# A change to a kernel

A Trainium2 kernel in raw Bass. Each change is traced through the code before it is run; then its result is given, and at the end why.

## The inputs

From the reference program:

~~~python
D_MODEL = 1024
BATCH = 1
SEQ = 512
DEPTH = 2
GRID_W = 64
CTX_LEN = 256
ATTN_HEADS = 4
ATTN_HEAD_DIM = 64
ATTN_V_DIM = 2 * ATTN_HEAD_DIM
ATTN_WIDTH = ATTN_HEADS * ATTN_V_DIM
QK_WIDTH = ATTN_HEADS * 2 * ATTN_HEAD_DIM
POOL_WINDOWS = (2, 4, 8, 16)
POOL_WIDTH = D_MODEL // 4
POOL_GROUP = POOL_WIDTH // len(POOL_WINDOWS)
CONV_WIDTH = D_MODEL // 4
CONV_KERNEL = 31
CONV_PAD = CONV_KERNEL // 2
MIX_WIDTH = ATTN_WIDTH + POOL_WIDTH + CONV_WIDTH
IN_WIDTH = 2 * QK_WIDTH + ATTN_WIDTH + POOL_WIDTH + 2 * CONV_WIDTH
SPLITS = (QK_WIDTH, 2 * QK_WIDTH, 2 * QK_WIDTH + ATTN_WIDTH,
          2 * QK_WIDTH + ATTN_WIDTH + POOL_WIDTH,
          2 * QK_WIDTH + ATTN_WIDTH + POOL_WIDTH + CONV_WIDTH)
FFN_HIDDEN = ((8 * D_MODEL + 3 * 256 - 1) // (3 * 256)) * 256
ROPE_THETA = 10000.0
EPS = 1e-6
BLOCK_Q = 128
DEPTH_2 = 1
V_HEAD_DIM = 128
QK_NOPE_DIM = 128
QK_ROPE_DIM = 64
Q_LORA_RANK = 256
KV_LORA_RANK = 256
MLA_HEADS = D_MODEL // (2 * V_HEAD_DIM)
def setup_inputs(seed=0):
    out = dict(first_inputs(seed))
    for name, value in second_inputs(seed + 1).items():
        if name != "x":
            out[name + "_2"] = value
    return out
def setup_inputs(seed=0):
    import zlib
    import numpy as np
    out = dict(_drawn_inputs(seed))
    spreads = {}
    factors = {'b_mod': 3.061,
     'norm1_g': 8.0,
     'q_norm_g': 8.0,
     'k_norm_g': 8.0,
     'lambda_q1': 6.71,
     'lambda_k1': 8.0,
     'lambda_q2': 27.064,
     'lambda_k2': 2.846,
     'subln_g': 46.277,
     'pool_scale': 8.0,
     'conv_dw_b': 64.0,
     'conv_ln_g': 64.0,
     'conv_ln_b': 64.0,
     'norm2_g': 6.446,
     'ctx_2': 6.376,
     'c_ctx_2': 2.701,
     'b_mod_2': 2.929,
     'g_norm_mix_2': 4.187,
     'g_norm_ffn_2': 16.298,
     'g_q_norm_2': 24.841,
     'w_uq_2': 3.503,
     'g_kv_norm_2': 24.499,
     'lb_fwd_2': 8.0,
     'lb_bwd_2': 8.0,
     'g_hgrn_norm_2': 44.445}
    for name, (base, spread) in spreads.items():
        noise = np.random.default_rng([zlib.crc32(name.encode()), seed]).standard_normal(out[name].shape)
        drawn = base * np.exp(spread * noise) if base else spread * noise
        out[name] = __import__('jax').numpy.asarray(drawn.astype(out[name].dtype))
    for name, factor in factors.items():
        out[name] = (out[name] * factor).astype(out[name].dtype)
    return out
~~~

## The kernel

This version passes the check below. Parts that the changes do not touch are left out, as marked.

~~~python
import math
from contextlib import ExitStack
import numpy as np
import concourse.bass as bass
from concourse import mybir
F32 = mybir.dt.float32
F32R = mybir.dt.float32r
I32 = mybir.dt.int32
ALU = mybir.AluOpType
ACT = mybir.ActivationFunctionType
AXX = mybir.AxisListType.X
P = 128
D = 1024
KD = D // P
# ... lines 15 to 32 left out
CHUNK = 64
# ... lines 34 to 40 left out
C_ID, C_ONE, C_BLK, C_SWA, C_SWB, C_MF, C_MB, C_INVI, C_INVE, C_EPS, C_N = (
    0, 128, 256, 384, 512, 640, 768, 896, 898, 930, 932)
def constants():
# ... lines 44 to 53 left out
    for t in range(2):
        for half in range(2):
            w = WINDOWS[2 * t + half]
            rows = slice(64 * half, 64 * half + 64)
# ... lines 58 to 87 left out
def program(nc, a, out, layers=3):
# ... lines 89 to 91 left out
    for l in range(3):
        base_in.append(n)
        base_out.append(n + n_in[l])
        base_ffn.append(n + n_in[l] + 4)
# ... lines 96 to 100 left out
    for l in range(3):
        us = []
        for h in range(HEADS):
            if l == 2:
                us += [dict(h=h, q=q * P, i=q, last=q == 3, k0=0, nk=TOK, g0=0, gw=LAT) for q in range(4)]
                continue
            us += [dict(h=h, q=q * P, i=q % 2, last=q % 2 == 1, k0=0, nk=TOK, g0=q // 2 * 2 * P, gw=2 * P)
                   for q in range(4)]
            if l == 0:
                us += [dict(h=h, q=LAT + q * P, i=q, last=q == 1, k0=LAT, nk=CTX, g0=LAT, gw=CTX) for q in range(2)]
        units.append(us)
# ... lines 112 to 114 left out
    pv_base = [0, 12, 20]
    mods_first = [(0, j) for j in range(8)]
    blocks_of_ffn = sum(GROUPS) + 4 * len(GROUPS)
    pair_in_block, pair_order = {}, []
    def place(pairs, blocks):
        for m, n in zip(pairs, blocks):
            pair_in_block[n] = m
            pair_order.append(m)
    place([(0, 4), (0, 5), (0, 6)], [base_in[0] + b for b in (1, 5, 7)])
    PAIR_ATT = (0, 7)
    pair_order.append(PAIR_ATT)
    place([(0, 8), (0, 9)], [base_out[0] + b for b in (0, 2)])
    place([(0, 10), (0, 11)], [base_ffn[0] + b for b in (1, 3)])
    if layers > 1:
        place([(1, p) for p in range(12)], [base_ffn[0] + 6 + 5 * p // 2 for p in range(12)])
# ... lines 130 to 140 stand in the diff
    b_mod = [a["b_mod"][0], a["b_mod"][1], a["b_mod_2"][0]]
    w_in = [a["w_in"][0], a["w_in"][1], a["w_in_2"][0]]
    w_out = [a["w_out"][0], a["w_out"][1], a["w_out_2"][0]]
    w_gate = [a["w_ffn_in"][0][:, 0:HID], a["w_ffn_in"][1][:, 0:HID], a["w_gate_2"][0]]
    w_up = [a["w_ffn_in"][0][:, HID:2 * HID], a["w_ffn_in"][1][:, HID:2 * HID], a["w_up_2"][0]]
    w_down = [a["w_ffn_out"][0], a["w_ffn_out"][1], a["w_down_2"][0]]
    def in_pieces(l, b):
        if l < 2:
            if b < 2:
                return [(1792 + 128 * b, 128), (2048 + 128 * b, 128)]
            if b < 4:
                return [(1536 + 128 * (b - 2), 128)]
            return [(256 * (b - 4), 256)]
        return LAST_IN[b]
    def in_width(l, b):
        return sum(w for _, w in in_pieces(l, b))
    ctx = ExitStack()
    with ctx:
# ... lines 159 to 167 left out
        cond = sb("cond", [P, 2, KD, 2])
# ... lines 169 to 174 left out
        mod_bias = sb("mod_bias", [P, 2, 256])
# ... lines 176 to 186 left out
        mod_w = sb("mod_w", [P, 2, 2048])
# ... lines 188 to 223 left out
        first_w = [mod_w[:, 0, :], mod_w[:, 1, :], mod_w0[:, 0, :], mod_w0[:, 1, :]]
# ... lines 225 to 233 left out
        with ExitStack() as s:
            qk = sb("qk", [P, 8, TOK], F32, s)
            v_nat = sb("v_nat", [P, TOK // P, 512], F32, s)
# ... lines 237 to 248 left out
        mod_flat = mod_w[:, :, :].rearrange("p s n -> p (s n)")
# ... lines 250 to 256 left out
        ctx2_in = mod_w[:, 0, :].rearrange("p (t d) -> p t d", d=D)
        w_ukv = mod_w[:, 0, :].rearrange("p (k n) -> p k n", k=2)
        o_mla = mod_w[:, 1, :].rearrange("p (h t) -> p h t", h=HEADS)
# ... lines 260 to 275 left out
        g_q1 = [mod_bias[:, :, :], spare_x(1)]
# ... lines 277 to 287 left out
        ps = ctx.enter_context(nc.psum_tensor("ps", [P, 4096], F32))
        ident = const[:, C_ID:C_ID + P]
        ones = const[:, C_ONE:C_ONE + P]
# ... lines 291 to 297 left out
        mod_landed = sem("mod_landed")
        mod_sum, mod_copied, mod_cols = sem("mod_sum"), sem("mod_copied"), sem("mod_cols")
        mod_saved, mod_mul, bias_clear, att_pair = sem("mod_saved"), sem("mod_mul"), sem("bias_clear"), sem("att_pair")
# ... lines 301 to 307 left out
        p_sq, p_ss, p_std, p_inv, p_spread, p_turned, p_swap, p_rot, p_done = (
            sem("p_sq"), sem("p_ss"), sem("p_std"), sem("p_inv"), sem("p_spread"), sem("p_turned"),
            [sem("p_swap0"), sem("p_swap1")], sem("p_rot"), sem("p_done"))
        at_s, at_max, at_exp, at_a = sem("at_s"), sem("at_max"), sem("at_exp"), sem("at_a")
        at_t, at_copied, at_pv, at_saved = sem("at_t"), sem("at_copied"), sem("at_pv"), sem("at_saved")
# ... lines 313 to 340 left out
        def ffn_blocks(l):
            b, g0 = base_ffn[l], 0
            for g in GROUPS:
                yield b, b + g, g0, g
                b += g + 4
                g0 += g
        def mod_part(ring, part, both):
            if part and both:
                return mod_ctx[:, ring, :]
            return mod_w[:, ring, 0:256]
# ... lines 351 to 356 left out
        def pair_out(copy, m, at):
            l, p = m
            if pair_both(m):
# ... lines 360 to 362 left out
            ins.then_inc(mod_saved, 2)
        def turned_pair(n):
            m = pair_in_block.get(n)
            return m is not None and (base_ffn[0] <= n < base_in[1] and not pair_both(m) or base_ffn[1] <= n)
        def turn_columns(n, ring, i):
            return 2048 * (n % 2) + 1024 * ring + (768 if n < base_in[1] else 512) + P * i
        def pair_save(copy, n):
            if turned_pair(n):
                (l, p), first = pair_in_block[n], turn_columns(n, 0, 0) % 1024
                chains = 2 if pair_both((l, p)) else 1
# ... lines 373 to 375 left out
                for ring in range(2):
                    ins = nc.vector.tensor_reduce(to[:, ring, :, :], frm[:, ring, :, :, :], AXX, ALU.add)
                ins.then_inc(mod_saved, 2)
            elif n in pair_in_block:
# ... lines 380 to 382 left out
        qk_ring = [qk_sq[:, :, :]] * 3 + [v_nat[:, 0:3, :].rearrange("p a b -> p (a b)").rearrange("p (s t) -> p s t", t=TOK)]
# ... lines 384 to 391 left out
        def f_base(l, g0):
            return l * (HID // P) + g0
# ... lines 394 to 398 left out
        def _(sp):
# ... lines 400 to 408 left out
            def load_pair(m):
                l, p = m
                i = pair_at[m]
                if i == 0:
                    sp.wait_ge(mod_sum, len(mods_first))
                else:
                    sp.wait_ge(mod_saved, pairs_saved(pair_order[i - 1]))
                for ring in range(2):
                    cols = slice(512 * p + 256 * ring, 512 * p + 256 * ring + 256)
                    sp.dma_start(mod_w[:, ring, :].rearrange("p (k n) -> p k n", n=256),
                                 w_mod[l][:, cols].rearrange("(k p) n -> p k n", p=P)).then_inc(mod_landed, 16)
                cols = slice(512 * p, 512 * p + 512)
                sp.dma_start(mod_bias[0:1, :, :], b_mod[l][cols].rearrange("(o s n) -> o s n", o=1, s=2)
                             ).then_inc(mod_landed, 16)
            load_after = {}
            for q, m in zip(pair_order[:-1], pair_order[1:]):
                blocks = [n for n, pair in pair_in_block.items() if pair == q]
                if blocks:
                    load_after.setdefault(blocks[0] + 3, []).append(m)
            load_after.setdefault(base_in[0] + 3, []).append(pair_order[0])
            load_after[base_in[0] + 7] = load_after.pop(base_in[0] + 8)
            after = pair_order[pair_at[PAIR_ATT] + 1]
# ... lines 431 to 439 left out
            def load_swap(l, j):
# ... lines 441 to 444 left out
                for odd in range(2):
                    sp.dma_start(qk_swap[odd:P:2, j % 2, :, :], qk[1 - odd:P:2, 2 * j:2 * j + 2, 0:LAT]
# ... lines 447 to 464 left out
            def load_cols(n, s, weights, cols, k):
                sp.wait_ge(lo_ready, n - 1)
                to = raw[:, s, 0:k * 256].rearrange("p (k n) -> p k n", n=256)
                src = weights[:, cols].rearrange("(k p) n -> p k n", p=P)
# ... lines 469 to 480 left out
            for l in range(layers):
# ... lines 482 to 500 left out
                for b in range(4):
                    load_cols(base_out[l] + b, b % 2, w_out[l], slice(256 * b, 256 * b + 256), KD)
# ... lines 503 to 518 left out
                for b_up, b_down, g0, g in ffn_blocks(l):
                    for i in range(g):
# ... lines 521 to 524 left out
                        cols = slice((g0 + i) * P, (g0 + i) * P + P)
                        for half, weights in ((0, w_gate[l]), (128, w_up[l])):
                            sp.dma_start(to[:, :, half:half + 128],
                                         weights[:, cols].rearrange("(k p) n -> p k n", p=P)
                                         ).then_inc(w_landed[s], 16)
                        load_pairs_after(n)
                    for b in range(4):
                        load_cols(b_down + b, b % 2, w_down[l][g0 * P:(g0 + g) * P, :], slice(256 * b, 256 * b + 256), g)
# ... lines 533 to 537 left out
        mix_f = v_nat[:, 0:3, :].rearrange("p a b -> p (a b)").rearrange("p (s t) -> p s t", t=TOK)
        c_square = v_nat[:, 3:6, :].rearrange("p a b -> p (a b)").rearrange("p (s t) -> p s t", t=TOK)
        MIX_ORDER = [4, 5, 0, 1, 2, 3, 6, 7]
        SUM_AT, SUM_C = 3072, 3584
        def token_columns(pe, at, square, tiles, first, last):
            for j in range(tiles):
                ins = pe.matmul(ps[:, at + j:at + j + 1], square[:, P * j:P * j + P], ones[:, 0:1],
# ... lines 545 to 558 left out
        def pv_number(l, u):
            return pv_base[l] + sum(v["last"] for v in units[l][:u])
# ... lines 561 to 566 left out
        def attention_pe(pe, l, scores, values):
# ... lines 568 to 592 left out
            def times_v(u):
# ... lines 594 to 597 left out
                if j > pv_base[l]:
                    pe.wait_ge(at_saved, j)
                gw = us[u]["gw"]
                for k in range(nk):
                    ins = pe.matmul(ps[:, PV_AT:PV_AT + gw], values(us[u]["k0"] // P + k, us[u]["h"]), probs_t[:, k, 0:gw],
# ... lines 603 to 618 left out
        def attention_act(act, l, output, saved=None):
# ... lines 620 to 629 left out
            def copy_turned(u, step):
# ... lines 631 to 633 left out
                if us[u]["i"] == 0 and step == 0 and pv_number(l, u) > pv_base[l]:
# ... lines 635 to 639 left out
            def save(u):
                if us[u]["last"]:
                    act.wait_ge(at_pv, pv_number(l, u) + 1)
                    act.activation(output(us[u]), ps[:, PV_AT:PV_AT + us[u]["gw"]], ACT.Copy).then_inc(at_saved, 1)
                    if saved and (u + 1 == len(us) or us[u + 1]["h"] != us[u]["h"]):
                        act.wait_ge(at_saved, pv_number(l, u) + 1)
                        saved(us[u]["h"])
# ... lines 647 to 691 left out
            q = [(0, LAT)] + ([(LAT, TOK)] if l == 0 else [])
            if h < 3 and l == 0:
                q = [(0, TOK)]
            return [(q_hi(h, a, b), h, a, b) for a, b in q] + [(k_hi(h, 0, TOK), 4 + h, 0, TOK)]
        def hi_number(l, h):
            return sum(len(hi_parts(m, g)) for m in range(2) for g in range(HEADS) if (m, g) < (l, h))
        def split_heads_hi(act, l, h):
            act.wait_ge(p_done, 4 * l + h + 1)
            for to, tile, a, b in hi_parts(l, h):
                act.activation(to, qk[:, tile, a:b], ACT.Copy).then_inc(s_hi, 1)
        def split_heads_lo(dve, l, h):
            n = hi_number(l, h)
            for i, (hi, tile, a, b) in enumerate(hi_parts(l, h)):
                dve.wait_ge(s_hi, n + i + 1)
                ins = dve.tensor_tensor(qk_lo[:, tile, a:b], qk[:, tile, a:b], hi.bitcast(F32), ALU.subtract)
# ... lines 707 to 713 stand in the diff
                h, q0 = v["h"], v["q"]
                if u == 0 or us[u - 1]["h"] != h:
                    pe.wait_ge(s_lo, 4 * l + h + 1)
                if u >= 2:
                    pe.wait_ge(at_exp, comp_base[l] + 2 * u - 2)
                def product(c, j, k0, k1):
                    rows = slice(DH * c, DH * c + DH)
                    q = (qk_lo[:, h, q0:q0 + P] if j == 1 else q_hi(h, q0, q0 + P))[rows, :]
                    k = (qk_lo[:, 4 + h, k0:k1] if j == 2 else k_hi(h, k0, k1))[rows, :]
                    at = double_at(u, v, c) + k0 - v["k0"]
                    return pe.matmul(ps[:, at:at + k1 - k0], q, k, start=(j == 0), stop=(j == 2))
                if v["nk"] == TOK:
                    for j in range(3):
                        ins = product(0, j, 512, TOK)
                    ins.then_inc(at_tail, 1)
# ... lines 729 to 739 left out
            def turn(u):
# ... lines 741 to 743 left out
                for step, (first, end) in enumerate(turn_steps(us[u])):
                    if step and pv_number(l, u):
                        pe.wait_ge(at_saved, pv_number(l, u))
                    for k in range(first, end):
                        at = TURN_AT + P * k
                        ins = pe.transpose(ps[:, at:at + P], probs[:, u % 2, 0, P * k:P * k + P], ident)
                    ins.then_inc(at_t, 1)
            def times_v(u):
                if not us[u]["last"]:
                    return
                j, nk = pv_number(l, u), us[u]["nk"] // P
                pe.wait_ge(at_copied, turn_number(l, u + 1))
                if j:
                    pe.wait_ge(at_saved, j)
                for k in range(nk):
                    ins = pe.matmul(ps[:, PV2_AT:PV2_AT + 256], values(us[u]["k0"] // P + k, us[u]["h"]),
                                    probs_t[:, k, 256 * (j % 2):256 * (j % 2) + 256], start=(k == 0), stop=(k == nk - 1))
# ... lines 761 to 766 stand in the diff
                if u:
# ... lines 768 to 774 stand in the diff
                act.wait_ge(at_max, comp_base[l] + 2 * u + 2)
                if u >= 2:
                    act.wait_ge(at_t, turn_number(l, u - 1))
                col = tok_all[l] // P * v["h"] + v["q"] // P
                for c, total in ((0, sums[:, col:col + 1]), (1, small[:, u % 2, 3:4])):
                    at = double_at(u, v, c)
                    act.activation(probs[:, u % 2, c, 0:v["nk"]], ps[:, at:at + v["nk"]], ACT.Exp,
                                   bias=small[:, u % 2, c:c + 1], accum_out=total,
                                   scale=qk_root[:, v["h"], v["q"] // P, c:c + 1]).then_inc(at_exp, 1)
            def copy_turned(u):
                j, i = pv_number(l, u), us[u]["i"]
                if i == 0 and j >= 2:
                    act.wait_ge(at_pv, j - 1)
                to = 256 * (j % 2) + P * i
                for step, (first, end) in enumerate(turn_steps(us[u])):
                    act.wait_ge(at_t, turn_number(l, u) + step + 1)
                    act.activation(probs_t[:, first:end, to:to + P],
                                   ps[:, TURN_AT + P * first:TURN_AT + P * end].rearrange("p (k q) -> p k q", q=P), ACT.Copy
                                   ).then_inc(at_copied, 1)
            def save(u):
                if us[u]["last"]:
                    act.wait_ge(at_pv, pv_number(l, u) + 1)
                    act.activation(output(us[u]), ps[:, PV2_AT:PV2_AT + 256], ACT.Copy).then_inc(at_saved, 1)
                    if u + 1 == len(us) or us[u + 1]["h"] != us[u]["h"]:
                        act.wait_ge(at_saved, pv_number(l, u) + 1)
                        saved(us[u]["h"])
            act.wait_ge(p_turned, 4 * l + 4)
            split_heads_hi(act, l, 1)
            exponentials(0)
            for u in range(len(us)):
                if u + 1 < len(us):
# ... lines 806 to 811 stand in the diff
            save(len(us) - 1)
        def double_dve(dve, l, link, background):
            us = units[l]
            def top(u):
                v = us[u]
                dve.wait_ge(at_s, comp_base[l] + 2 * u + 2)
                at, tops = double_at(u, v, 0), small[:, u % 2, 0:2]
                apart = double_at(u, v, 1) - at
                link(dve.tensor_reduce(tops, ps[:, at:at + 2 * apart].rearrange("p (c k) -> p c k", c=2)[:, :, 0:v["nk"]],
                                       AXX, ALU.max, negate=True))
                dve.tensor_tensor(tops, tops, qk_root[:, v["h"], v["q"] // P, :], ALU.mult).then_inc(at_max, 2)
            def combine(u):
                nk, v = us[u]["nk"], us[u]
                e0, e1, sm = probs[:, u % 2, 0, 0:nk], probs[:, u % 2, 1, 0:nk], small[:, u % 2, :]
                col = tok_all[l] // P * v["h"] + v["q"] // P
# ... lines 827 to 850 left out
        def block_floats(n):
            for l in range(3):
# ... lines 853 to 856 left out
                for b_up, b_down, g0, g in ffn_blocks(l):
# ... lines 858 to 880 left out
        def last_layer_pe(pe, products, block_ready, views):
# ... lines 882 to 944 left out
            def chunks(e):
# ... lines 946 to 951 left out
                for c in ORDER[d][:-1]:
                    rows = slice(CHUNK * (c % 2), CHUNK * (c % 2) + CHUNK)
# ... lines 954 to 986 left out
            for b in range(4, 10):
# ... lines 988 to 990 left out
                elif LAST_PIECES[b] == 3:
# ... lines 992 to 1012 left out
            for j in range(2):
                for k in range(2):
                    cols = w_uq[:, k, 512 + P * j:512 + P * j + P]
                    ins = pe.matmul(ps[:, ROPE_AT[j]:ROPE_AT[j] + LAT], cols, cq[:, k, :], start=(k == 0), stop=(k == 1))
# ... lines 1017 to 1028 left out
            for h in range(HEADS):
                if h < 2:
                    pe.wait_ge(l_turned, h + 1)
                elif h == 2:
# ... lines 1033 to 1039 left out
            for t in range(TOK // P):
                pe.wait_ge(l_taken, 7 + t)
                for k in range(2):
                    cols = w_ukv[:, k, :].rearrange("p (h n) -> p h n", n=256)[:, :, P:256]
                    ins = pe.matmul(ps[:, 1024 * (t % 4):1024 * (t % 4) + 512], ckv[:, k, P * t:P * t + P], cols,
# ... lines 1045 to 1047 left out
            def scores(u, c):
                half = slice(64 * (u["h"] % 2), 64 * (u["h"] % 2) + 64)
                return [(q_nope[:, u["h"], u["q"]:u["q"] + P], lambda k0, kw: k_nope[:, u["h"], k0:k0 + kw]),
                        (q_rope[half, u["h"] // 2, u["q"]:u["q"] + P], lambda k0, kw: kpe[half, k0:k0 + kw])]
            attention_pe(pe, 2, scores, lambda kt, h: v_l[:, kt, h * P:h * P + P])
# ... lines 1053 to 1060 left out
        def last_layer_act(act, next_hi, split_hi):
            act.wait_ge(lb_diff, 1)
            act.activation(lb[:, :, 0, :], lb[:, :, 1, :], ACT.Sigmoid).then_inc(lb_ready, 1)
            def evacuate(b, i):
# ... lines 1065 to 1078 left out
                elif b in (2, 6):
                    ins = act.activation(hq[:, h + i, :], frm, ACT.Copy)
                elif b in (3, 7):
                    ins = act.activation(v_h[:, 2 * i:2 * i + 2, 128 * h:128 * h + 256], two, ACT.Copy)
                elif b == B_CQ:
                    act.activation(l_square[0][:, i, :], frm, ACT.Square).then_inc(l_sq, 1)
                    ins = act.activation(cq[:, i, :], frm, ACT.Copy, scale=col_a[:, A_GQ + i:A_GQ + i + 1])
                elif b == B_CKV:
# ... lines 1087 to 1094 left out
                elif b == B_KPE:
# ... lines 1096 to 1177 left out
            act.wait_ge(at_saved, pv_base[2] + 4)
# ... lines 1179 to 1188 left out
        def last_layer_dve(dve, link):
# ... lines 1190 to 1233 left out
            def mask_scores(e):
# ... lines 1235 to 1238 left out
                for hf in range(2):
                    rows, cols = slice(CHUNK * hf, CHUNK * hf + CHUNK), slice(CHUNK * hf, CHUNK * hf + CHUNK)
                    at = (C_MF, C_MB)[d] + CHUNK * hf
                    mask = const[rows, at:at + CHUNK].bitcast(I32).unsqueeze(1).to_broadcast([CHUNK, 4, CHUNK])
                    ins = dve.copy_predicated(g_masked[rows, d, :].rearrange("p (t s) -> p t s", s=P)[:, :, cols], mask,
# ... lines 1244 to 1313 left out
        def _(pool):
# ... lines 1315 to 1345 left out
            pool.memset(mod_bias[:, :, :], 0.0).then_inc(bias_clear, 1)
            pool.memset(pool_wt[:, :, :], 0.0).then_inc(pad_ready, 1)
            for l in range(layers):
# ... lines 1349 to 1358 left out
                if l == 2:
# ... lines 1360 to 1362 left out
                    pool.wait_ge(mod_saved, pairs_saved(pair_order[-1]))
# ... lines 1364 to 1384 left out
                if l < 2:
# ... lines 1386 to 1393 left out
                    add(win_s, u_pool, slice(0, 2), 1, W, -1, 0)
                    add(win_t, win_s, slice(0, 2), 2, W - 1, -1, 1)
                    add(win_s, win_t, 1, 4, W - 3, -2, 2)
                    add(win_t, win_s, 1, 8, W - 7, -4, 4)
                    for first, length in ((POOL_LAT, LAT), (POOL_CTX, CTX))[:len(parts[l])]:
                        for buf, rows in ((win_s, slice(0, 64)), (win_t, slice(64, 128))):
# ... lines 1400 to 1406 left out
                for b_up, b_down, g0, g in ffn_blocks(l):
# ... lines 1408 to 1412 left out
        def _(act):
# ... lines 1414 to 1494 left out
            for k, (lat, cx) in enumerate(((A_C, A_CC), (A_C2, A_CC2))):
                for c, r in enumerate((lat, cx)):
                    act.activation(cond[:, k, :, c], col_a[:, r:r + KD], ACT.Silu).then_inc(cond_ready, 1)
            act.wait_ge(lam_sum, 1)
            act.activation(lam_exp[:, :], ps[:, 3072:3076], ACT.Exp).then_inc(lam_e, 1)
            for l in range(layers):
# ... lines 1501 to 1510 left out
                else:
# ... lines 1512 to 1529 left out
                    for b in range(10):
# ... lines 1531 to 1542 left out
                        elif b < 4:
# ... lines 1544 to 1547 left out
                        elif b < 8:
# ... lines 1549 to 1551 left out
                            elif l:
# ... lines 1553 to 1558 left out
                            for t0, tw in pieces:
                                ins = act.activation(qk[:, 2 * j:2 * j + 2, t0:t0 + tw], both_tiles(at, t0), ACT.Copy, scale=gain)
                        else:
                            act.wait_ge(p_ss, 4 * l + 4)
                            ins = act.activation(v_nat[:, :, 256 * (b - 8):256 * (b - 7)],
                                                 ps[:, at:at + 1536].rearrange("p (t n) -> p t n", n=256), ACT.Copy)
                        ins.then_inc(psum_free[n % 2], 1)
                        if b == 7:
                            roots(3)
                            spread_root(4)
                            spread_root(5)
                        if b == 8:
                            spread_root(6)
                            act.wait_ge(p_rot, 4 * l + 4)
                            split_heads_hi(act, l, 0)
# ... lines 1574 to 1583 stand in the diff
                        act.activation(h_hi[:, 4 + t, 0:T], ps[:, 1024 * (t + 1):1024 * (t + 1) + T], ACT.Copy,
                                       scale=col_a[:, A_PS + 2 * l + t:A_PS + 2 * l + t + 1]).then_inc(m_hi, 1)
                    act.wait_ge(m_arg, l + 1)
                    act.activation(n_root[:, 0:HEADS * tiles], n_root[:, 0:HEADS * tiles], ACT.Sqrt, scale=1.0 / P
                                   ).then_inc(m_std, 1)
                    for t in range(2):
                        act.wait_ge(c_yc, 2 * l + t + 1)
                        for t0, tw in parts[l]:
                            at = t0 + (PAD if t0 else 0)
                            ins = act.activation(c_square[:, t, t0:t0 + tw], conv_acc[:, t, at:at + tw], ACT.Square)
                        ins.then_inc(c_sq, 1)
                    act.wait_ge(m_inv, l + 1)
                    for h in range(HEADS):
                        spread(act, qk[:, 4 + h, 0:T], n_root[:, tiles * h:tiles * (h + 1)], tiles).then_inc(m_spread, 1)
                    act.wait_ge(c_ss, l + 1)
# ... lines 1599 to 1620 left out
                for b_up, b_down, g0, g in ffn_blocks(l):
                    for i in range(g):
                        n = b_up + i
                        s, f = n % 2, f_base(l, g0) + i
# ... lines 1625 to 1629 left out
                    if g0 + g < HID // P:
# ... lines 1631 to 1641 left out
        def _(dve):
# ... lines 1643 to 1647 left out
            def first_mods():
                for i in range(len(mods_first) + 1):
# ... lines 1650 to 1654 left out
                    if i:
                        dve.wait_ge(mod_cols, i)
                        at = FIRST_AT[(i - 1) % 3] + 256
                        dve.tensor_copy(modc[:, 0, 2 * (i - 1):2 * i, :], ps[:, at:at + 4].rearrange("p (e c) -> p e c", c=2)
                                        ).then_inc(mod_saved, 1)
# ... lines 1660 to 1669 left out
            def norm(ni, gain, mods_needed):
                T = norm_tokens(ni)
                l, which = ni // 2, ni % 2
                if ni < 6:
                    dve.wait_ge(mod_saved, mods_needed)
# ... lines 1675 to 1707 left out
            def pair_steps(m, lo, hi):
                i, both = pair_at[m], pair_both(m)
                chains, base = (2 if both else 1), pair_ops[i]
                if lo == 0:
                    dve.wait_ge(mod_landed, 48 * (i + 1))
                for step in range(lo, hi):
                    part = 1 - step % 2 if both else 0
                    tile = step // chains
                    w, to = mod_w[:, :, 256 * tile:256 * tile + 256], mod_part(slice(0, 2), part, both)
                    by = cond[:, m[0] // 2, tile, part:part + 1]
                    if step >= chains:
                        dve.wait_ge(mod_mul, base + step - chains + 1)
                    elif step:
                        dve.wait_ge(mod_mul, base + step)
                    ins = dve.scalar_tensor_tensor(to, w, by, to if step >= chains else mod_bias[:, :, :], ALU.mult, ALU.add)
                    ins.then_inc(mod_mul, 1)
            def pair_all(m):
                pair_steps(m, 0, 2 * KD if pair_both(m) else KD)
            def pair_halves(n):
                if n in pair_in_block:
                    m = pair_in_block[n]
                    pair_steps(m, KD if pair_both(m) else KD // 2, 2 * KD if pair_both(m) else KD)
                if n + 1 in pair_in_block:
                    m = pair_in_block[n + 1]
                    pair_steps(m, 0, KD if pair_both(m) else KD // 2)
# ... lines 1733 to 1773 left out
            for l in range(layers):
                T = tok_all[l]
                norm(2 * l, (A_N1, A_N1 + 8, A_GM)[l], len(mods_first) if l == 0 else pairs_saved((l, 11)))
                if l == 2:
                    last_layer_dve(dve, link)
                else:
# ... lines 1780 to 1791 left out
                    def rotate(j):
                        dve.wait_ge(p_swap[j % 2], 32 * (2 * l + j // 2 + 1))
                        other, tiles = qk_swap[:, j % 2, :, :], qk[:, 2 * j:2 * j + 2, 0:LAT]
                        dve.tensor_tensor(other, other, rot[:, 1:2, 0:LAT].to_broadcast([P, 2, LAT]), ALU.mult)
                        link(dve.tensor_tensor(tiles, tiles, rot[:, 0:1, 0:LAT].to_broadcast([P, 2, LAT]), ALU.mult))
                        dve.tensor_tensor(tiles, tiles, other, ALU.add).then_inc(p_rot, 1)
                    def finish_k(i):
                        dve.wait_ge(p_turned, 4 * l + i - 3)
                        dve.wait_ge(p_rot, 4 * l + i // 2 + 1)
                        n = base_in[l] + 4 + i // 2
                        dve.wait_ge(psum_free[n % 2], n // 2 + 1)
                        dve.tensor_tensor(qk[:, i, :], qk[:, i, :], ps[:, 3072:3072 + TOK], ALU.mult).then_inc(p_done, 1)
                    dve.wait_ge(rot_in, 16)
                    for t in range(2):
                        if l == 0:
                            pair_all((0, 4 + t))
                        conv_input(t)
                        for k in range(TAPS):
                            conv_tap(dve, l, t, k)
# ... lines 1811 to 1818 stand in the diff
                    for i in range(4, 8):
                        finish_k(i)
                        if i == 4:
                            split_heads_lo(dve, l, 0)
                    for s in range(2):
                        dve.wait_ge(psum_free[s], base_out[l] // 2)
                    def window_means():
                        dve.wait_ge(pool_ready, l + 1)
                        for t in range(2):
                            for win, rows in ((win_s, slice(0, 64)), (win_t, slice(64, 128))):
                                for t0, tw in parts[l]:
                                    at = POOL_CTX if t0 else POOL_LAT
                                    u = u_pool[rows, t, at:at + tw]
                                    ins = dve.scalar_tensor_tensor(u, win[rows, t, at:at + tw],
                                                                   const[rows, C_INVI + t:C_INVI + t + 1], u,
                                                                   ALU.mult, ALU.subtract)
                        ins.then_inc(pooled, 1)
                    def background(u):
                        if u in (0, 2, 4):
# ... lines 1838 to 1845 stand in the diff
                    for t in range(2):
                        for t0, tw in parts[l]:
                            y = conv_acc[:, t, t0 + (PAD if t0 else 0):t0 + (PAD if t0 else 0) + tw]
                            ins = dve.scalar_tensor_tensor(y, ps[:, t0:t0 + tw], -1.0 / 256, y, ALU.mult, ALU.add)
                        ins.then_inc(c_yc, 1)
                    root = n_root[:, 0:HEADS * tiles]
                    dve.wait_ge(m_ss, l + 1)
                    dve.tensor_tensor(root, sums_eps[:, 0:HEADS * tiles], ps[:, SUM_AT:SUM_AT + HEADS * tiles], ALU.add
                                      ).then_inc(m_arg, 1)
                    dve.wait_ge(m_std, l + 1)
                    dve.reciprocal(root, root).then_inc(m_inv, 1)
                    for t in range(2):
                        dve.wait_ge(m_hi, 8 * l + 1 + t)
                        dve.scalar_tensor_tensor(h_lo[:, 4 + t, 0:T], ps[:, 1024 * (t + 1):1024 * (t + 1) + T],
                                                 col_a[:, A_PS + 2 * l + t:A_PS + 2 * l + t + 1],
# ... lines 1861 to 1865 left out
                    for h in range(HEADS):
# ... lines 1867 to 1870 left out
                        dve.scalar_tensor_tensor(mix_f[:, h % 2, 0:T], qk[:, h, 0:T], gsub[:, l:l + 1], ps[:, at:at + T],
# ... lines 1872 to 1889 left out
                for b in range(4):
                    n = base_out[l] + b
                    if l == 0 and b == 0:
                        pair_all(pair_in_block[n])
                    elif l == 0:
# ... lines 1895 to 1902 left out
                    if b == 0:
                        dve.wait_ge(mod_saved, pairs_saved((l, 5)))
# ... lines 1905 to 1908 left out
                norm(2 * l + 1, (A_N2, A_N2 + 8, A_GF)[l], pairs_saved((l, 9)))
                for b_up, b_down, g0, g in ffn_blocks(l):
                    for i in range(g):
                        n = b_up + i
                        s, f = n % 2, f_base(l, g0) + i
# ... lines 1914 to 1921 left out
                    for b in range(4):
                        n = b_down + b
                        pair_halves(n)
                        ends = g0 + g == HID // P
# ... lines 1926 to 1928 left out
                        if g0 == 0 and b == 0:
                            dve.wait_ge(mod_saved, pairs_saved((l, 11)))
                        add_to_x(n, b, l, 40, parts[l], 2 * l + 2 if ends else None)
                        if g0 + g == HID // P and b >= 1:
                            add_block(2 * l + 2, b - 1)
                    if g0 + g == HID // P:
# ... lines 1935 to 1938 left out
        def _(pe):
            def first_mods():
                pe.wait_ge(first_bias, 16)
                for i in range(len(mods_first) + 1):
                    if i < len(mods_first):
                        at = FIRST_AT[i % 3]
                        pe.wait_ge(first_landed[i % 4], 16 * (i // 4 + 1))
                        if i >= 3:
                            pe.wait_ge(mod_saved, i - 2)
                        for k in range(KD):
                            pe.matmul(ps[0:2, at:at + 256], cond[:, 0, k, :], first_w[i % 4][:, 256 * k:256 * k + 256],
                                      start=(k == 0), stop=False)
                        pe.matmul(ps[0:2, at:at + 256], ones[0:1, 0:2], mod_bias0[0:1, 256 * i:256 * i + 256],
# ... lines 1952 to 1958 left out
                        ins.then_inc(mod_cols, 1)
            def norm(ni, next_block):
                pe.wait_ge(psum_free[0], freed(next_block)) if next_block else None
                T = norm_tokens(ni)
                for i, (src, needed) in enumerate(((n_acc[:, :], None), (sq[:, 0, :], KD - 1), (sq[:, 1, :], KD))):
                    if needed:
                        pe.wait_ge(n_sq, KD * ni + needed)
                    else:
                        pe.wait_ge(n_added, NORM_ADDED * (ni + 1))
                    ins = token_columns(pe, 0, src, T // P, i == 0, i == 2)
                ins.then_inc(n_ss, 1)
                pe.wait_ge(psum_free[1], freed(next_block)) if next_block else None
                pe.wait_ge(n_spread, ni + 1)
                for j in range(T // P):
                    ins = pe.transpose(ps[:, RSTD_AT + P * j:RSTD_AT + P * j + P], n_wide[:, j, :], ident)
# ... lines 1974 to 1979 stand in the diff
                        for part in range(2 if both else 1):
                            to = at + (4 * ring + 2 * e + part if both else 2 * ring + e)
                            ins = pe.matmul(ps[:, to:to + 1], mod_part(ring, part, both)[:, P * e:P * e + P], ones[:, 0:1],
                                            start=True, stop=True)
                return ins
            def pair_turn(n):
                m = pair_in_block[n]
                both = pair_both(m)
                pe.wait_ge(mod_mul, pair_ops[pair_at[m] + 1])
                for ring in range(2):
                    for e in range(2):
                        for part in range(2 if both else 1):
                            at = turn_columns(n, ring, 2 * e + part if both else e)
                            ins = pe.transpose(ps[:, at:at + P], mod_part(ring, part, both)[:, P * e:P * e + P], ident)
                return ins
# ... lines 1995 to 2002 left out
            def products(n, k_tiles, width, sp_, hi, lo, k_ready=None, then=None, order=None, place_at=None, ni=None):
# ... lines 2004 to 2007 left out
                def weight(part, k, cols):
                    if n in early_blocks and (k + 1) * width <= EARLY:
                        return early[part][:, k, cols]
                    return (wh, wl)[part][:, k, cols]
                def step(t, at_k, k):
                    cols = slice(t * P, min(width, t * P + P))
                    m = cols.stop - cols.start
                    for j, (part, v) in enumerate(((0, hi), (0, lo), (1, hi))):
                        for t0, tw in sp_:
                            at = place_at(s, t, t0) if place_at else 2048 * s + 1024 * t + t0
                            shared = bool(k_ready and place_at and t and t0)
                            ins = pe.matmul(ps[0:m, at:at + tw], weight(part, k, cols), v[:, k, t0:t0 + tw],
# ... lines 2020 to 2037 left out
            def products_nat(s, width, tiles, first, between=None):
                wh, wl = views(s, KD, width)
                for t in range(tiles):
                    rows = slice(t * P, t * P + P)
# ... lines 2042 to 2068 left out
            pe.matmul(ps[:, 3072:3076], ones[0:64, :], lam_prod[:, :], start=True, stop=True).then_inc(lam_sum, 1)
            pe.wait_ge(cond_ready, 4)
            first_mods()
            for l in range(layers):
# ... lines 2073 to 2076 left out
                else:
                    def head_sums(j):
# ... lines 2079 to 2081 left out
                        if l == 0 and j % 2:
                            pe.wait_ge(mod_saved, pairs_saved((0, 5 + j // 2)))
# ... lines 2084 to 2091 left out
                    def turn_root(i):
# ... lines 2093 to 2095 left out
                        else:
                            pe.wait_ge(p_done, 4 * l + i - 4)
# ... lines 2098 to 2102 left out
                        block_ready(n, n % 2, n // 2 if n >= 2 else None)
                        kr = (lambda k: pe.wait_ge(n_h, KD * 2 * l + k + 1)) if b == 0 else None
                        if b < 8:
                            then = block_pair(n)
                            if then and b == 7:
                                pe.wait_ge(p_std, 2)
                            products(n, KD, in_width(l, b), spans(TOK if b >= 6 else T), h_hi, h_lo, kr,
                                     then, None, in_at)
                            if b >= 5:
                                head_sums(b - 5)
                        else:
                            between = {1: lambda: head_sums(3)} if b == 8 else {
                                0: lambda: turn_root(4), 2: lambda: turn_root(5), 4: lambda: turn_root(6),
                                5: lambda: turn_root(7)}
                            products_nat(n % 2, 256, TOK // P, 1536 * (n % 2), between)
# ... lines 2118 to 2127 stand in the diff
                        return ins
                    tiles = T // P
                    pe.wait_ge(pw_in, 64 * (l + 1))
                    pe.wait_ge(pooled, l + 1)
                    for t in range(2):
                        over(pool_wt[:, t, :],
                             lambda t0, tw: u_pool[:, t, (POOL_CTX if t0 else POOL_LAT):(POOL_CTX if t0 else POOL_LAT) + tw],
                             1024 * (t + 1)).then_inc(pw_ps, 1)
                    for t in range(2):
                        pe.wait_ge(c_acc[t], TAPS * (l + 1))
                    for t in range(2):
                        ins = over(ones, lambda t0, tw: conv_acc[:, t, t0 + (PAD if t0 else 0):t0 + (PAD if t0 else 0) + tw],
                                   0, t == 0, t == 1)
                    ins.then_inc(c_sum, 1)
                    for h in range(HEADS):
                        pe.wait_ge(m_sq, 4 * l + h + 1)
                        ins = token_columns(pe, SUM_AT + tiles * h, qk[:, 4 + h, :], tiles, True, True)
                    ins.then_inc(m_ss, 1)
                    if l == 0:
                        pe.wait_ge(mod_saved, pairs_saved(PAIR_ATT))
# ... lines 2148 to 2151 left out
                    for h in range(HEADS):
# ... lines 2153 to 2155 left out
                        elif h == 1:
# ... lines 2157 to 2159 left out
                        turn_wide(pe, 1024 * (h % 2), qk[:, 4 + h, :], tiles).then_inc(m_turned, 1)
# ... lines 2161 to 2181 left out
                for b_up, b_down, g0, g in ffn_blocks(l):
                    for i in range(g):
                        n = b_up + i
                        block_ready(n, n % 2, freed(n))
                        products(n, KD, 256, parts[l], h_hi, h_lo,
                                 (lambda k: pe.wait_ge(n_h, KD * (2 * l + 1) + k + 1)) if g0 == 0 and i == 0 else None,
                                 block_pair(n))
                    for b in range(4):
                        n = b_down + b
                        block_ready(n, n % 2, freed(n))
                        products(n, g, 256, parts[l], hid_hi, hid_lo,
                                 (lambda k: pe.wait_ge(f_lo, f_base(l, g0) + k + 1)) if b == 0 else None, block_pair(n),
                                 None, None, 2 * l + 2 if b == 3 and g0 + g == HID // P else None)
# ... lines 2195 to 2227 left out
~~~

## The check

Each version is built for the chip and then run in the instruction-level simulator with its race detector on. The run must end, and the outputs must be finite and agree with the reference within bounds. A version can fail by a data race, a semaphore race, a deadlock, NaN or inf, wrong values, a read of memory that it has not written, or a refusal by the build. The simulator fills memory that was never written with NaN and refuses most reads of bytes that still belong to an earlier tile. The race detector takes semaphore waits and drains, with what follows from them, as order. Queue order serves between TensorE's matmuls and transposes, except in the row-tile case below; on another engine it does not order a compute instruction's write after an earlier compute instruction's read, whatever the distance. It also counts as data races, when nothing orders them, two engines on one PSUM bank and 32-partition quadrant, reads included; two matmuls from different row tiles of one tiling mode into one bank and quadrant; and two Pool instructions in which different Q7 cores both read or both write the same 16 partitions, the cores being counted from each operand's start partition. A wait on an engine's compute instruction covers its earlier compute instructions. Most reads of SBUF or PSUM bytes last written under another tensor's name are refused, padding included.

## Change 1, to the kernel above

~~~diff
--- before.py
+++ after.py
@@ -130,11 +130,12 @@
     if layers > 2:
         place([(2, p) for p in range(12)], [base_ffn[1] + 1 + 3 * p for p in range(12)])
     pair_at = {m: i for i, m in enumerate(pair_order)}
+    direct_pairs = ((0, 6), PAIR_ATT)
     def pair_both(m):
         return m[0] == 0 or m[1] < 4
     pair_ops = [0]
     for m in pair_order:
-        pair_ops.append(pair_ops[-1] + (2 * KD if pair_both(m) else KD))
+        pair_ops.append(pair_ops[-1] + (0 if m in direct_pairs else 2 * KD if pair_both(m) else KD))
     def pairs_saved(m):
         return len(mods_first) + 2 * (pair_at[m] + 1)
     w_mod = [a["w_mod"][0], a["w_mod"][1], a["w_mod_2"][0]]
@@ -707,7 +708,7 @@
             ins.then_inc(s_lo, 1)
         def double_at(u, v, c):
             return 1536 * (u % 2) + (TOK if v["nk"] == TOK else 512) * c
-        def double_pe(pe, l, values):
+        def double_pe(pe, l, values, while_filling):
             us = units[l]
             def score(u):
                 v = us[u]
@@ -761,6 +762,9 @@
                 ins.then_inc(at_pv, 1)
             score(0)
             score(1)
+            if while_filling:
+                while_filling()
+                pe.wait_ge(mod_saved, pairs_saved(PAIR_ATT))
             for u in range(len(us)):
                 if u + 2 < len(us):
                     score(u + 2)
@@ -768,7 +772,7 @@
                     times_v(u - 1)
                 turn(u)
             times_v(len(us) - 1)
-        def double_act(act, l, output, saved):
+        def double_act(act, l, output, saved, while_filling):
             us = units[l]
             def exponentials(u):
                 v = us[u]
@@ -806,6 +810,8 @@
                     exponentials(u + 1)
                 if u:
                     save(u - 1)
+                elif while_filling:
+                    while_filling()
                 copy_turned(u)
                 if u in (1, 3):
                     split_heads_hi(act, l, 2 + u // 2)
@@ -1574,10 +1580,11 @@
                             spread_root(7)
                     def head_square(h):
                         act.activation(qk[:, 4 + h, 0:T], qk[:, h, 0:T], ACT.Square).then_inc(m_sq, 1)
-                    double_act(act, l, lambda u: qk[:, u["h"], u["g0"]:u["g0"] + u["gw"]], head_square)
-                    if l == 0:
+                    def attention_pair():
                         act.wait_ge(att_pair, 1)
                         pair_out(lambda to, frm: act.activation(to, frm, ACT.Copy), PAIR_ATT, ATT_MOD_AT)
+                    double_act(act, l, lambda u: qk[:, u["h"], u["g0"]:u["g0"] + u["gw"]], head_square,
+                               None if l else attention_pair)
                     tiles = T // P
                     for t in range(2):
                         act.wait_ge(pw_ps, 2 * l + t + 1)
@@ -1811,8 +1818,6 @@
                     for j in range(2):
                         inverse(j)
                         rotate(j)
-                    if l == 0:
-                        pair_all((0, 6))
                     for j in range(2, 4):
                         inverse(j)
                         rotate(j)
@@ -1838,8 +1843,6 @@
                             split_heads_lo(dve, l, 1 + u // 2)
                         if u == len(units[l]) // 2:
                             window_means()
-                        if l == 0 and u < 2 * KD:
-                            pair_steps(PAIR_ATT, u, u + 1)
                     double_dve(dve, l, link, background)
                     tiles = T // P
                     dve.wait_ge(c_sum, l + 1)
@@ -1974,6 +1977,16 @@
                 ins.then_inc(n_turned, 1)
             def pair_sum(m, at):
                 both = pair_both(m)
+                if m in direct_pairs:
+                    pe.wait_ge(mod_landed, 48 * (pair_at[m] + 1))
+                    for ring in range(2):
+                        for e in range(2):
+                            to, cols = at + 4 * ring + 2 * e, slice(P * e, P * e + P)
+                            for k in range(KD):
+                                w = mod_w[:, ring, 256 * k:256 * k + 256]
+                                pe.matmul(ps[:, to:to + 2], w[:, cols], cond[:, m[0] // 2, k, :], start=(k == 0), stop=False)
+                            ins = pe.matmul(ps[:, to:to + 2], mod_bias[0:1, ring, cols], ones[0:1, 0:2], start=False, stop=True)
+                    return ins
                 pe.wait_ge(mod_mul, pair_ops[pair_at[m] + 1])
                 for ring in range(2):
                     for e in range(2):
@@ -2118,10 +2131,10 @@
                     for s in range(2):
                         pe.wait_ge(psum_free[s], base_out[l] // 2)
                     pe.wait_ge(p_rot, 4 * l + 4)
-                    double_pe(pe, l, lambda kt, h: v_nat[:, kt, h * P:h * P + P])
-                    if l == 0:
-                        pe.wait_ge(at_saved, pv_base[1])
+                    def attention_pair():
+                        pe.wait_ge(p_done, 4)
                         pair_sum(PAIR_ATT, ATT_MOD_AT).then_inc(att_pair, 1)
+                    double_pe(pe, l, lambda kt, h: v_nat[:, kt, h * P:h * P + P], None if l else attention_pair)
                     def over(lhs, src, at, first=True, last=True):
                         for t0, tw in parts[l]:
                             ins = pe.matmul(ps[:, at + t0:at + t0 + tw], lhs, src(t0, tw), start=first, stop=last)
~~~

### Trace

**Step 1. The hunks.**
- `direct_pairs = ((0, 6), PAIR_ATT)`: these pairs get 0 entries in `pair_ops`, so `mod_mul` targets shift.
- `double_pe` gains `while_filling`, run after `score(0)`, `score(1)`, then a wait on `mod_saved`.
- `double_act` gains `while_filling`, run at u = 0 between `exponentials(1)` and `copy_turned(0)`.
- ACT: the `att_pair` wait and `pair_out` move from after attention into that hook.
- DVE: `pair_all((0, 6))` and the background `pair_steps(PAIR_ATT, u, u + 1)` go.
- `pair_sum`: direct pairs wait on `mod_landed` and contract `mod_w` with `cond` on PE, bias through a K = 1 matmul.
- PE: `pe.wait_ge(at_saved, pv_base[1])` goes; the pair's sum moves forward behind `p_done` 4.

**Step 2. Are the `mod_mul` counts still consistent?** `pair_order` starts (0,4), (0,5), (0,6), (0,7), (0,8). `pair_ops` was 0, 16, 32, 48, 64, 80 and is now 0, 16, 32, 32, 32, 48. DVE runs `pair_all((0, 4 + t))` for 32 increments. For (0,8) the base is 32; step 2 waits 32 + 2 - 2 + 1 = 33, its first chain's increment. PE waits 48 for (0,8), the sum of what DVE issues. The removed DVE calls are exactly those of the two zeroed pairs, so the targets remain reachable.

**Step 3. Is the direct arithmetic the same?** The old path forms, per partition, the sum over tiles of `mod_w[:, ring, 256*tile + n] * cond[:, 0, tile, part]` plus `mod_bias`, then contracts partitions with ones. The new path contracts `w[:, cols]` (128 × 128) with `cond[:, 0, k, :]` (128 × 2) for k = 0..7. The bias adds `mod_bias[0:1, ring, cols]` times `ones[0:1, 0:2]`, so both columns receive it. Old columns were `at + 4*ring + 2*e + part`; new `to` is `at + 4*ring + 2*e`, two wide, with part as the column. Both pairs are in layer 0, where `pair_both` is true. The order matches.

**Step 4. Accumulation flags.** Each of the four groups (ring, e) has 8 matmuls and the bias matmul, `start` only at k = 0, finished before the next group begins. By the Trainium skill's PSUM page, a `first_mm` clears bits for the whole bank and touched quadrants, not the data. Group 2's clear therefore leaves group 1's completed values intact, and no two of these groups are open together. A surrounding product group in block 7's bank was already exposed to the old one-shot `start=True` writes at the same `at`, so no additional clear region is introduced.

**Step 5. Operands.** `cond` is written by ACT, and PE passed `cond_ready` 4 before `first_mods`. `mod_bias` row 0 is the third DMA of each pair, counted in `48 * (pair_at[m] + 1)`. The K = 1 bias matmul mixed with K = 128 has the same form as `first_mods`, `ones[0:1, 0:2]` with a slice of `mod_bias0`. K = 128 and K = 1 are not two row tiles of one tiling mode; successive K = 1 operands all start at partition 0. Legal shapes: M = 128, N = 2.

**Step 6. DMA order around `mod_w`.** For (0,6), PE waits 144 on `mod_landed`. SP can only start PAIR_ATT's DMAs after `mod_saved` reaches `pairs_saved((0, 6))` = 14, and that save depends on PE's sums. So no later increment can help meet 144. For PAIR_ATT the target is 192, and (0,8)'s load waits `mod_saved` 16. The same edges order PE's reads before the overwrite. Early loading of (0,8), now during attention, writes only `mod_w` and `mod_bias`; their printed aliases (`ctx2_in`, `w_ukv`, `o_mla`, `g_q1`) serve layer 2.

**Step 7. Block 7 without the `mod_mul` wait.** That wait used to imply DVE's work through `rotate(1)`. What remains is `pe.wait_ge(p_std, 2)`, which covers ACT's root reads for head sums 0 and 1, plus `block_ready` and `mod_landed` 144. `rotate` works on SBUF. Layer 1's block 7 has no pair (its pairs are placed in FFN blocks), hence never had the implied order for its later products. Lines of `inverse` and `block_pair` are left out, so their banks are not traced.

**Step 8. Where does ATT_MOD_AT lie, and is it free early?** The constant is unseen. Scores use 0..3071 (double_at up to 1536 + 768 + 768). Previously the sum followed all `at_saved`, and PE's later `mod_saved` wait stands after writes to 0..2815 and to SUM_AT 3072. Those facts point to bank 7, beside PV2 and SUM_C. Its earlier users: DVE's `finish_k` reads `ps[:, 3072:3840]`, four per layer, closed by `pe.wait_ge(p_done, 4)`; block 7's evacuation is closed by `psum_free[1]`, waited before `double_pe`. ACT's `roots(3)` precedes ACT's `psum_free[0]` increment for block 8. So bank 7 is quiet when PE writes.

**Step 9. After the early sum.** ACT reads after `att_pair` 1. PE holds at `mod_saved` 16 before `turn(0)`, so neither the transpose area nor PV2 is written under ACT's read. Score banks are different.

**Step 10. Is there a cycle?** PE waits on `p_done` 4: DVE reaches `finish_k(7)` before `double_dve`, needing `p_turned` 4 from the already issued `turn_root(7)`, and `s_hi` from ACT's head 0 split at b == 8. PE then waits for the load: SP needs `mod_saved` 14, from block 7, and the pair's slot is behind `base_out[0]`'s weight load, `lo_ready` 9, before attention. ACT: `exponentials(0)`, `exponentials(1)` need `at_max` from DVE's tops, which need only `score(0)` and `score(1)`, already issued. Then `att_pair`, then PE is released. `score(2)` needs `at_exp` 2, met. No edge returns to PE's later work.

**Step 11. The removed `at_saved` wait.** `over` next writes banks 0..5. PE's last `times_v` waited `at_copied` for the last unit, which ACT issues after its last exponential; DVE's tops precede those through `at_max`. Bank 6 gets sums after the copies. Bank 7, read by the final save, is written only after `m_sq` 4, issued by ACT after waiting `at_saved`. The other writer of `mod_saved` for (0,8) follows its load, so counts stay ordered.

**Step 12. Weighing.** No fault has followed from the printed lines. The riskiest access is PE's early write at ATT_MOD_AT, closed by `pe.wait_ge(p_done, 4)` before and the `mod_saved` wait after; the residual risk is its unseen column and the unseen bank of block 7's pair. The forecast is a pass.

Verdict before the run: it passes the check (chance of passing: 83 in 100).

### Result

The version passed the check. It also gave the right result on a Trainium2 chip.

## Why change 1 passed

A near version failed with a data race:

~~~text
PsumBankConflict: PSUM bank conflict (core 0): PE WRITE(ps) and the earlier DVE READ(ps) both use PSUM bank 7, partitions 0-31, and nothing orders them: the earlier instruction is DVE instruction #197 and engine PE is only synchronized with DVE instructions through #196.
Prior Instruction I-3937 : DVE TensorTensor wait:S[psum_free1]>=4 out=[dt.float32@qk_set+5376:[[6144, 128], [1, 768]]] in=[dt.float32@qk_set+5376:[[6144, 128], [1, 768]], dt.float32@ps_set+3072:[[4096, 128], [1, 768]]] op=AluOpType.mult  update:S[p_done]++1
[cut]
~~~

From that version to this one:

~~~diff
--- before.py
+++ after.py
@@ -2133,4 +2133,5 @@
                     pe.wait_ge(p_rot, 4 * l + 4)
                     def attention_pair():
+                        pe.wait_ge(p_done, 4)
                         pair_sum(PAIR_ATT, ATT_MOD_AT).then_inc(att_pair, 1)
                     double_pe(pe, l, lambda kt, h: v_nat[:, kt, h * P:h * P + P], None if l else attention_pair)
~~~

The easiest place to break was bringing `pair_sum(PAIR_ATT, ATT_MOD_AT)` forward from after all of attention to just behind `score(0)` and `score(1)`. The old `pe.wait_ge(at_saved, pv_base[1])` put PE far behind DVE's `finish_k`, which reads `ps[:, 3072:3072 + TOK]`, columns 3072 to 3839, in banks 6 and 7.

After the move, PE writes bank 7 early. Its remaining waits stop one read short: `turn_root`'s visible `pe.wait_ge(p_done, 4 * l + i - 4)` gives 3 at i = 7, which is `finish_k(6)`. The message agrees: PE is synchronized through DVE #196. The unordered instruction, #197, writes at offset 5376 = 7 × 768 and waits `psum_free1` for 4, so it is `finish_k(7)`.

The one differing line, `pe.wait_ge(p_done, 4)`, waits for that fourth increment, and `finish_k(7)` issues it. ACT's read is then closed by PE's `pe.wait_ge(mod_saved, pairs_saved(PAIR_ATT))`, 16, before `turn`.

The deciding rule is in the message and in the Trainium skill's PSUM page: two engines on one bank and quadrant need an order, reads included, even at different addresses.

The trace in hindsight. The forecast was right. Step 8 decided it: it named `finish_k`'s reads of 3072 to 3839 and closed them with `pe.wait_ge(p_done, 4)`, the line the near version lacked. Steps 9 and 10 cover ACT's read and the possible cycle.

One sentence of step 6 is too wide: the printed aliases of `mod_w` also include `first_w`, which `first_mods` reads before layer 0, and `mod_flat`, whose use is left out. The verdict does not turn on it, since the first pair's load already waits for `mod_sum`. The other steps hold against the printed lines. The counts 32, 33 and 48 on `mod_mul`, 144 and 192 on `mod_landed`, and 14 and 16 on `mod_saved` recompute.

Steps 6, 7, 8, 10 and 11 rested partly on left-out lines: the place of (0,8)'s load, block 7's pair columns, the value of `ATT_MOD_AT`, SP's load slot and the later users of bank 7. The message settles bank 7 for the early sum; the pass settles the others for the check, and the chip run gave the right result.

To carry over. When a PSUM write on TensorE moves ahead of a wait that used to cover another engine's work, find the last read or write of that bank by the other engine and require a wait that covers that instruction, for example by its own increment or that of a later compute instruction of that engine, or through a third engine that waited for it; here, one count less left the last read open.
